# A change to a kernel

A Trainium2 kernel in Tile for eight cores. Each change is traced through the code before it is run; then its result is given, and at the end why.

## The inputs

From the reference program:

~~~python
D_MODEL = 1024
BATCH = 1
SEQ = 2048
DEPTH = 1
GRID_W = 64
CTX_LEN = 256
FOURIER_WIDTH = D_MODEL // 4
FOURIER_GROUPS = 4
FOURIER_GROUP_DIM = FOURIER_WIDTH // FOURIER_GROUPS
RET_WIDTH = D_MODEL - FOURIER_WIDTH
RET_HEADS = 6
RET_V_DIM = RET_WIDTH // RET_HEADS
RET_QK_DIM = RET_V_DIM // 2
RET_QK_WIDTH = RET_HEADS * RET_QK_DIM
RET_CHUNK = 128
ROPE_BASE = 10000.0
D_FF = -(-8 * D_MODEL // (3 * 256)) * 256
PROJ_WIDTH = FOURIER_WIDTH + 2 * RET_QK_WIDTH + 2 * RET_WIDTH
LN_EPS = 1e-6
DEEPNORM_ALPHA = (2.0 * DEPTH) ** 0.25
DEEPNORM_BETA = (8.0 * DEPTH) ** -0.25
kernel_name = "hymba_fnet_retnet_deepnorm_dit"
F32 = jnp.float32
_first_inputs = setup_float32
_narrow_inputs = setup_float32
~~~

The reference program's inputs, by name, type and shape, before any split over the cores:

~~~text
x: bfloat16 [1, 2048, 1024]
c: bfloat16 [1, 1024]
ctx: bfloat16 [1, 256, 1024]
c_ctx: bfloat16 [1024]
w_mod: bfloat16 [1, 1024, 6144]
b_mod: bfloat16 [1, 6144]
w_in: bfloat16 [1, 1024, 2560]
w_out: bfloat16 [1, 1024, 1024]
decay_fwd: bfloat16 [1, 6]
decay_bwd: bfloat16 [1, 6]
ln1_g: bfloat16 [1, 1024]
ln1_b: bfloat16 [1, 1024]
w_ffn_gate: bfloat16 [1, 1024, 2816]
w_ffn_up: bfloat16 [1, 1024, 2816]
w_ffn_down: bfloat16 [1, 2816, 1024]
ln2_g: bfloat16 [1, 1024]
ln2_b: bfloat16 [1, 1024]
~~~

## The kernel

This version passes the check below. Parts that the changes do not touch are left out, as marked.

~~~python
import numpy as np
import ml_dtypes
from contextlib import ExitStack
import concourse.bass as bass
import concourse.tile as tile
from concourse import mybir
from concourse.libnrt import PhysicalAddress, get_dma_mask_from_physical, logical_to_physical_core_id
BF = mybir.dt.bfloat16
F32 = mybir.dt.float32
ACTF = mybir.ActivationFunctionType
ALU = mybir.AluOpType
ALPHA = 2.0 ** 0.25
EPS = 1e-6
GROUPS = [list(range(8))]
NB = ml_dtypes.bfloat16
def input_shard_spec():
    return {"x": (None, ("core_a", "core_b", "hbm"), None)}
def _tables():
    N = 2048
    n = np.arange(1024)
    dft = np.zeros((8, 8, 128, 512), np.float64)
    for i in range(8):
# ... lines 23 to 65 left out
    ident = np.eye(128)
    return (dft.astype(NB), cb.astype(NB), rope.astype(NB).reshape(8, 128, 512), small.astype(NB), ident.astype(NB))
def kernel(tc, ins, outs):
# ... lines 69 to 71 left out
    dft_d = nc.inline_tensor(dft_np, name="dft_tab")
# ... lines 73 to 79 left out
    V, A, G, T, S = nc.vector, nc.scalar, nc.gpsimd, nc.tensor, nc.sync
    E = mybir.EngineType
    IO = dict(allow_small_or_imprecise_dtypes=True)
    with ExitStack() as es:
        P = es.enter_context(tc.sbuf_pool(name="persist", bufs=1))
        PS = es.enter_context(tc.psum_pool(name="ps", bufs=1))
        W2 = es.enter_context(tc.sbuf_pool(name="ffnw", bufs=1))
        es.enter_context(tc.manual_schedule(engines={E.PE, E.DVE, E.Activation, E.Pool, E.SP}))
        def ps(tag, shape=(128, 512), dt=F32):
            return PS.tile(list(shape), dt, name=tag, tag=tag, bufs=4 if tag == "y" else 2)
        ident = P.tile([128, 128], BF, name="ident")
        ident32 = P.tile([16, 16], F32, name="ident32")
        x_sb = [P.tile([128, 1024], BF, name=f"x{t}") for t in range(2)]
        mixT = P.tile([128, 8, 256], BF, name="mixT")
        modT = P.tile([128, 16, 2], F32, name="modT")
        mod2T = P.tile([128, 16], F32, name="mod2T")
        gt2b = P.tile([128, 1024], BF, name="gt2b")
        x1 = [P.tile([128, 1024], BF, name=f"x1_{t}") for t in range(2)]
        u2T = P.tile([128, 8, 256], BF, name="u2T")
        eps_t = P.tile([128, 1], F32, name="eps")
        eps_a = P.tile([128, 1], F32, name="epsa")
        mhalf = P.tile([128, 6], F32, name="mhalf")
        sel = P.tile([8, 4, 128], BF, name="sel")
        gtb = P.tile([8, 512], BF, name="gtb")
        mall2 = P.tile([8, 512], F32, name="mall2")
        ph1 = ExitStack()
        Bp = ph1.enter_context(tc.sbuf_pool(name="phB", bufs=1))
        phA = ExitStack()
        Q = phA.enter_context(tc.sbuf_pool(name="phA", bufs=1))
        ctx_sb = [Q.tile([128, 1024], BF, name=f"ctx{t}") for t in range(2)]
        hat_ = Q.tile([128, 2, 1024], BF, name="hatx", tag="hat", bufs=1)
        hat = [hat_[:, t, :] for t in range(2)]
        wctx = Q.tile([128, 8, 288], BF, name="wctx")
        c_sb = Q.tile([16, 128], BF, name="c_sb")
        zeros = mixT[:, 0:2, :].rearrange("p a b -> p (a b)")
        ones = P.tile([1, 32], BF, name="ones")
        wm1 = Q.tile([128, 8, 256], BF, name="wm1", tag="w256", bufs=3)
        bm1 = Q.tile([1, 256], BF, name="bm1")
        rope = Q.tile([128, 2, 2, 2, 64], BF, name="rope")
        small = Bp.tile([128, 126], BF, name="small")
        lgin = Bp.tile([128, 12], BF, name="lgin")
        bm2 = Q.tile([1, 512], BF, name="bm2")
        cbt = Bp.tile([128, 2, 128], BF, name="cbt")
        msg = Bp.tile([128, 1376], BF, name="msg")
        recv = Bp.tile([128, 8, 1376], BF, name="recv")
# ... lines 125 to 129 left out
        A.dma_start(out=c_sb[0:8, :], in_=ins["c"][0].rearrange("(k p) -> k p", p=128))
        A.dma_start(out=c_sb[8:16, :], in_=ins["c_ctx"][:].rearrange("(k p) -> k p", p=128))
        A.dma_start(out=ident[:], in_=ident_d[:, :])
        S.dma_start(out=x_sb[0][:], in_=x_d[0:128, :])
        S.dma_start(out=x_sb[1][:], in_=x_d[128:256, :])
        A.preload_act_table_set("natural_log_exp_and_others")
        pid = nc.sync.partition_id()
        pidg = nc.gpsimd.partition_id()
        S.dma_start(out=wm1[:], in_=wm_v[:, :, bass.ds(pid * 256, 256)])
        S.dma_start(out=bm1[:], in_=ins["b_mod"][:, bass.ds(pid * 256, 256)])
        S.dma_start(out=ident32[:], in_=ident32_d[:, :])
        sc_sb = Bp.tile([128, 8, 32], BF, name="sc_sb")
        mrow = Q.tile([128, 64], F32, name="mrow")
# ... lines 143 to 149 left out
        def warm(tag, n, cols=512):
            p_ = ps(tag)
            for _ in range(n):
                T.matmul(p_[:, 0:cols], lhsT=zeros[:, 0:128], rhs=zeros[:, 0:cols], start=True, stop=True)
        def load_w(name, c0, n):
            t_ = Q.tile([128, 8, n], BF, name=name, tag="w256" if n == 256 else "wp", bufs=3 if n == 256 else 2)
            S.dma_start(out=t_[:], in_=w_in_v[:, :, c0:c0 + n])
            return t_
        def load_w768(t_, c0, i):
            S.dma_start(out=t_[:, :, i * 384:(i + 1) * 384], in_=w_in_v[:, :, c0 + i * 384:c0 + (i + 1) * 384])
            return t_[:, :, i * 384:(i + 1) * 384]
        wk = load_w("wk", 640, 384)
        S.dma_start(out=lgin[:, 0:6], in_=ins["decay_fwd"][:, :].to_broadcast([128, 6]))
        S.dma_start(out=lgin[:, 6:12], in_=ins["decay_bwd"][:, :].to_broadcast([128, 6]))
        S.dma_start(out=small[:], in_=small_d[bass.ds(pid, 1)].rearrange("o p c -> (o p) c"))
        S.dma_start(out=rope[:].rearrange("p a b c d -> p (a b c d)"),
                    in_=rope_d[bass.ds(pid, 1)].rearrange("o p c -> (o p) c"))
        zpos = Bp.tile([128, 2, 2], F32, name="zpos")
        G.iota(zpos[:, 0, :], [[-128, 2]], base=255, channel_multiplier=-1, **IO)
        G.iota(zpos[:, 1, :], [[128, 2]], base=0, channel_multiplier=1, **IO)
        ex = Q.tile([128, 256], F32, name="ex")
        G.iota(ex[0:64, :], [[1, 256]], base=1, channel_multiplier=0, **IO)
        G.iota(ex[64:128, :], [[-1, 256]], base=256, channel_multiplier=0, **IO)
        rel = Q.tile([128, 3, 128], F32, name="rel")
        G.iota(rel[:, 0:2, :], [[128, 2], [1, 128]], base=0, channel_multiplier=-1, **IO)
        G.iota(rel[:, 2, :], [[-1, 128]], base=128, channel_multiplier=1, **IO)
        relA = Q.tile([128, 128], F32, name="relA")
        relB = Q.tile([128, 128], F32, name="relB")
        G.tensor_scalar(out=relA[:], in0=rel[:, 0, :], scalar1=0.0, scalar2=None, op0=ALU.max)
        G.tensor_scalar(out=relB[:], in0=rel[:, 0, :], scalar1=-1.0, scalar2=0.0, op0=ALU.mult, op1=ALU.max)
        def stats(st, hh, src):
            V.bn_stats(out=st[:, hh, :], in_=src)
        def new_st(tag, n=2):
            st = P.tile([128, n, 6], F32, name="st" + tag, tag=f"st{n}", bufs=4)
            mv = P.tile([128, 2], F32, name="mv" + tag, tag="mv", bufs=4)
            rs = P.tile([128, 1], F32, name="rs" + tag, tag="rs", bufs=4)
            return st, mv, rs
        def aggr_ln(st, mv, rs, eps=None):
            V.bn_aggr(out=mv[:], in_=st[:].rearrange("p a b -> p (a b)"))
            A.activation(out=rs[:], in_=mv[:, 1:2], func=ACTF.Ln, bias=(eps_t if eps is None else eps)[:])
            A.activation(out=rs[:], in_=rs[:], func=ACTF.Exp, scale=-0.5)
        def aggr_pow(st, mv, rs, eps):
            V.bn_aggr(out=mv[:], in_=st[:].rearrange("p a b -> p (a b)"))
            V.tensor_scalar_add(rs[:], mv[:, 1:2], eps)
            G.tensor_tensor(out=rs[:], in0=rs[:], in1=mhalf[:, 0:1], op=ALU.pow)
        def normalize(dst, src, mv, rs):
            V.tensor_scalar(out=dst, in0=src, scalar1=mv[:, 0:1], scalar2=rs[:], op0=ALU.subtract, op1=ALU.mult)
        def halves(tl):
            return tl[:, 0:512], tl[:, 512:1024]
        e_sb = Q.tile([128, 2, 8], F32, name="e_sb")
        mall = Q.tile([16, 256], F32, name="mall")
        trp = {}
        def transposes(nm, src, t):
            for half in range(2):
                if t == 0:
                    trp[nm, half] = ps("y", (128, 4, 256), BF)
                for k in range(4):
                    T.transpose(trp[nm, half][:, k, t * 128:(t + 1) * 128],
                                src[:, (half * 4 + k) * 128:(half * 4 + k + 1) * 128], ident[:])
        def modulate(nm, dst, ci):
            for kk in range(8):
                src = trp[nm, kk // 4][:, kk % 4, :]
                if kk >= 4:
                    A.activation(out=dst[:, kk, :], in_=src, func=ACTF.Identity,
                                 bias=modT[:, kk, ci:ci + 1], scale=modT[:, 8 + kk, ci:ci + 1])
                else:
                    V.tensor_scalar(out=dst[:, kk, :], in0=src, scalar1=modT[:, 8 + kk, ci:ci + 1],
                                    scalar2=modT[:, kk, ci:ci + 1], op0=ALU.mult, op1=ALU.add)
        lg = Bp.tile([128, 12], F32, name="lg")
        lt1 = Bp.tile([128, 12], F32, name="lt1")
        lgp = Bp.tile([128, 6], F32, name="lgp")
        lgs = Bp.tile([128, 6], F32, name="lgs")
        zt = Bp.tile([128, 2, 2, 6], F32, name="zt")
        wcmb = Bp.tile([128, 9, 6], F32, name="wcmb")
        xiT = Bp.tile([128, 6, 256], BF, name="xiT")
        D = Bp.tile([128, 6, 2, 256], BF, name="Dmask")
        diag = Bp.tile([128, 54, 64], BF, name="diag")
        dup = Bp.tile([128, 2, 64], BF, name="dup")
        def mask_off(h):
            A.activation(out=D[:, h, 0, 128:256], in_=rel[:, 1, :], func=ACTF.Exp, scale=lg[:, h:h + 1])
            A.activation(out=D[:, h, 1, 0:128], in_=rel[:, 2, :], func=ACTF.Exp, scale=lg[:, 6 + h:7 + h])
        def mask_diag(h, n):
            A.activation(out=D[:, h:h + n, 0, 0:128], in_=tm[:, h:h + n, :], func=ACTF.Exp)
        def xi_head(h):
            A.activation(out=xiT[:, h, :], in_=ex[:], func=ACTF.Exp, scale=lgp[:, h:h + 1])
        diag_todo = [(s_, h) for h in range(6) for s_ in range(9)]
        def diags(n, eng=G):
            for _ in range(min(n, len(diag_todo))):
                s_, h = diag_todo.pop(0)
                eng.tensor_scalar(out=diag[:, s_ * 6 + h, :], in0=dup[:, 0, :], scalar1=wcmb[:, s_, h:h + 1], scalar2=None, op0=ALU.mult)
        with tc.collective(replica_groups=GROUPS, shared_outs=[mall[:]], sems=1) as cc:
            warm("y", 7)
            pc = ps("b", (128, 2, 8), BF)
            T.transpose(pc[:].rearrange("p a b -> p (a b)"), c_sb[:], ident[0:16, 0:16])
            A.activation(out=e_sb[:], in_=pc[:], func=ACTF.Exp, scale=-1.0)
            A.activation(out=e_sb[:], in_=e_sb[:], func=ACTF.Ln, bias=1.0)
            A.activation(out=e_sb[:], in_=e_sb[:], func=ACTF.Exp, scale=-1.0)
            warm("y", 6)
            st0, st1 = new_st("x0"), new_st("x1")
            stats(st0[0], 0, x_sb[0][:, 0:512])
            stats(st0[0], 1, x_sb[0][:, 512:1024])
            aggr_ln(*st0)
            V.tensor_tensor(out=sc_sb[:, :, 0:2].rearrange("p k c -> p c k"), in0=pc[:], in1=e_sb[:], op=ALU.mult)
            stats(st1[0], 0, x_sb[1][:, 0:512])
            normalize(hat[0], x_sb[0][:], st0[1], st0[2])
            stats(st1[0], 1, x_sb[1][:, 512:1024])
            def gemv(p_, n, w, bias):
                for k in range(8):
                    for j in range(4):
                        T.matmul(p_[32 * j:32 * j + 32, 0:n], lhsT=sc_sb[:, k, :], rhs=w(k, j), start=k == 0, stop=False)
                for j in range(4):
                    T.matmul(p_[32 * j:32 * j + 32, 0:n], lhsT=ones[:], rhs=bias[:, j * n:(j + 1) * n], start=False, stop=True)
            def bcast(dst, src, rows, n, sem):
                inc = 0
                for j in range(4):
                    inc += cc.remote_dma_broadcast_einops(dst[:, j * n:(j + 1) * n], src[32 * j:32 * j + rows, :],
                                                          remote_sem=sem, repeat="R p f -> S (R p) f")
                cc.wait_inc(sem, inc, acquire=[dst[:]])
            pm = ps("a")
            gemv(pm, 64, lambda k, j: wm1[:, k, 64 * j:64 * j + 64], bm1)
# ... lines 270 to 276 left out
            wvt = Q.tile([128, 8, 768], BF, name="wvt", tag="wv", bufs=1)
# ... lines 278 to 282 left out
        wf = load_w("wf", 0, 256)
        wq = load_w("wq", 256, 384)
        wm2 = []
        for i in range(2):
            t_ = Q.tile([128, 8, 256], BF, name=f"wm2_{i}", tag="w256", bufs=3)
            S.dma_start(out=t_[:], in_=wm_v[:, :, bass.ds(pid * 512 + 2048 + 256 * i, 256)])
            wm2.append(t_)
        S.dma_start(out=bm2[:], in_=ins["b_mod"][:, bass.ds(pid * 512 + 2048, 512)])
        wgt_ = Q.tile([128, 8, 768], BF, name="wgt", tag="wv", bufs=1)
        wgt = []
        def big(name, shape):
            return W2.tile(shape, BF, name=name, tag="fw", bufs=4)
        tm = W2.tile([128, 16, 128], F32, name="dtmp", tag="fw", bufs=4)
        dft = big("dft", [128, 8, 512])
# ... lines 297 to 302 left out
        V.tensor_copy(out=modT[:, 0:8, :].rearrange("p (r j) c -> p j r c", j=2), in_=pmt[:, :, 0:4, :])
        V.tensor_scalar_add(modT[:, 8:16, :].rearrange("p (r j) c -> p j r c", j=2), pmt[:, :, 4:8, :], 1.0)
        uT = Q.tile([128, 8, 256], BF, name="uT")
# ... lines 306 to 308 left out
        V.tensor_scalar(out=lt1[:], in0=lgin[:], scalar1=-1.0, scalar2=None, op0=ALU.mult)
        V.tensor_tensor(out=lt1[:], in0=lgin[:], in1=lt1[:], op=ALU.min)
        A.activation(out=lt1[:], in_=lt1[:], func=ACTF.Exp)
        A.activation(out=lt1[:], in_=lt1[:], func=ACTF.Ln, bias=1.0)
        V.tensor_scalar(out=lg[:], in0=lgin[:], scalar1=0.0, scalar2=None, op0=ALU.min)
        V.tensor_tensor(out=lg[:], in0=lg[:], in1=lt1[:], op=ALU.subtract)
        V.tensor_copy(out=lgp[0:64, :], in_=lg[0:64, 0:6])
        V.tensor_copy(out=lgp[64:128, :], in_=lg[64:128, 6:12])
# ... lines 317 to 320 left out
        V.tensor_tensor(out=wcmb[:], in0=lgs[:].unsqueeze(1).to_broadcast([128, 9, 6]),
                        in1=small[:, 0:54].rearrange("p (s h) -> p s h", s=9), op=ALU.mult)
        A.activation(out=wcmb[:], in_=wcmb[:], func=ACTF.Exp)
        V.tensor_tensor(out=wcmb[:], in0=wcmb[:], in1=small[:, 54:108].rearrange("p (s h) -> p s h", s=9), op=ALU.mult)
# ... lines 325 to 328 left out
        A.activation(out=zt[:], in_=zt[:], func=ACTF.Exp)
        def proj_mm(wt, ts, n, tag="a"):
            p_ = [ps(tag) for _ in ts]
            for k in range(8):
                for i, t in enumerate(ts):
                    T.matmul(p_[i][:, 0:n], lhsT=uT[:, k, t * 128:(t + 1) * 128], rhs=wt[:, k, :], start=k == 0, stop=k == 7)
            return p_
        def rope_raw(psrc, nm):
            raw = Q.tile([128, 384], BF, name="raw" + nm, tag="raw", bufs=2)
            A.copy(out=raw[:], in_=psrc[:, 0:384])
            return raw
        def do_rope(raw, t, qk, nm):
            t1 = Q.tile([128, 6, 64], BF, name="rt1" + nm, tag="rt1", bufs=2)
            t2 = Q.tile([128, 6, 2, 2, 16], BF, name="rt2" + nm, tag="rt2", bufs=2)
            r = Bp.tile([128, 6, 64], BF, name="r" + nm)
            raw3 = raw[:].rearrange("p (h e) -> p h e", h=6)
            V.tensor_tensor(out=t1[:], in0=raw3, in1=rope[:, t, qk, 0, :].unsqueeze(1).to_broadcast([128, 6, 64]), op=ALU.mult)
            raw5 = raw[:].rearrange("p (h a b e) -> p h a b e", h=6, a=2, b=2)
            sn = rope[:, t, qk, 1, :].rearrange("p (a b e) -> p a b e", a=2, b=2)
            for b in range(2):
                V.tensor_tensor(out=t2[:, :, :, b, :], in0=raw5[:, :, :, 1 - b, :],
                                in1=sn[:, :, b, :].unsqueeze(1).to_broadcast([128, 6, 2, 16]), op=ALU.mult)
            V.tensor_tensor(out=r[:].rearrange("p h e -> p (h e)"), in0=t1[:].rearrange("p h e -> p (h e)"),
                            in1=t2[:].rearrange("p h a b e -> p (h a b e)"), op=ALU.add)
            return r
        k_r, kz = [], []
        def k_side(raw, t):
            k_r.append(do_rope(raw, t, 1, f"k{t}"))
            z_ = Bp.tile([128, 6, 2, 64], BF, name=f"kz{t}")
            for d in range(2):
                V.tensor_tensor(out=z_[:, :, d, :], in0=k_r[t][:],
                                in1=zt[:, d, t, :].unsqueeze(2).to_broadcast([128, 6, 64]), op=ALU.mult)
            kz.append(z_)
        with tc.collective(replica_groups=GROUPS, shared_outs=[recv[:], mall2[:]], sems=2) as cc:
            pk = proj_mm(wk, (0, 1), 384)
            raws = [rope_raw(pk[t], f"k{t}") for t in range(2)]
            for j in range(3):
                G.tensor_copy(out=wctx[:, :, 64 * j:64 * j + 64], in_=wk[:, :, bass.ds(((pidg * 3 + j) // 4) * 64, 64)])
            k_side(raws[0], 0)
            diags(6)
            G.tensor_copy(out=wctx[:, :, 192:288], in_=wvt[:, :, bass.ds(pidg * 96, 96)])
            for i in range(2):
                wgt.append(load_w768(wgt_, 1792, i))
            S.dma_start(out=cbt[:], in_=cb_d[:, :, :])
            diags(34)
            v_sb = [Bp.tile([128, 768], BF, name=f"v{t}") for t in range(2)]
            cst_ = [new_st("c0"), new_st("c1")]
            for i in range(2):
                for t in range(2):
                    p_, = proj_mm(wv[i], (t,), 384, "b")
                    A.copy(out=v_sb[t][:, i * 384:(i + 1) * 384], in_=p_[:, 0:384])
                    mask_off(2 * i + t)
                    if i == 0 and t == 0:
                        stats(cst_[0][0], 0, ctx_sb[0][:, 0:512])
                        stats(cst_[0][0], 1, ctx_sb[0][:, 512:1024])
                        V.bn_aggr(out=cst_[0][1][:], in_=cst_[0][0][:].rearrange("p a b -> p (a b)"))
                        k_side(raws[1], 1)
                        stats(cst_[1][0], 0, ctx_sb[1][:, 0:512])
                        stats(cst_[1][0], 1, ctx_sb[1][:, 512:1024])
                        V.bn_aggr(out=cst_[1][1][:], in_=cst_[1][0][:].rearrange("p a b -> p (a b)"))
                    if i == 1:
                        A.activation(out=cst_[t][2][:], in_=cst_[t][1][:, 1:2], func=ACTF.Ln, bias=eps_t[:])
                        A.activation(out=cst_[t][2][:], in_=cst_[t][2][:], func=ACTF.Exp, scale=-0.5)
                        normalize(ctx_sb[t][:], ctx_sb[t][:], cst_[t][1], cst_[t][2])
            for h in range(4):
                xi_head(h)
            for t in range(2):
                transposes("c", ctx_sb[t], t)
            zu = Bp.tile([128, 4, 3], F32, name="zu")
            zum = Bp.tile([128, 4, 6], F32, name="zum")
            ztf = zt[:].rearrange("p d t h -> p (d t) h")
            ucT = Q.tile([128, 8, 256], BF, name="ucT", tag="hat", bufs=1)
            modulate("c", ucT, 1)
            for j in range(3):
                V.tensor_tensor(out=zum[:], in0=ztf,
                                in1=small[:, 108 + 6 * j:114 + 6 * j].unsqueeze(1).to_broadcast([128, 4, 6]), op=ALU.mult)
                V.tensor_reduce(out=zu[:, :, j:j + 1], in_=zum[:], op=ALU.add, axis=mybir.AxisListType.X)
            p_, = proj_mm(wf, (0,), 256, "b")
            A.copy(out=msg[:, 864:1120], in_=p_[:, 0:256])
            for h in range(6):
                A.activation(out=tm[:, h, :], in_=relB[:], func=ACTF.Identity, scale=lg[:, 6 + h:7 + h])
            for i, r in enumerate((0, 1, 6, 7)):
                V.tensor_copy(out=sel[:, i, :], in_=ident[0:8, r:r + 1].to_broadcast([8, 128]))
            pcs = [ps("y"), ps("y")]
            for k in range(8):
                for t in range(2):
                    T.matmul(pcs[t][:, 0:288], lhsT=ucT[:, k, t * 128:(t + 1) * 128], rhs=wctx[:, k, :], start=k == 0, stop=k == 7)
            kcz, vc = [], []
            for t in range(2):
                kcz.append(Bp.tile([128, 3, 2, 64], BF, name=f"kcz{t}"))
            for t in range(2):
                z_ = kcz[t]
                for d in range(2):
                    V.tensor_tensor(out=z_[:, :, d, :], in0=pcs[t][:, 0:192].rearrange("p (j e) -> p j e", j=3),
                                    in1=zu[:, 2 * d + t, :].unsqueeze(2).to_broadcast([128, 3, 64]), op=ALU.mult)
                v_ = Bp.tile([128, 96], BF, name=f"vc{t}")
                A.copy(out=v_[:], in_=pcs[t][:, 192:288])
                vc.append(v_)
            p_, = proj_mm(wf, (1,), 256, "b")
            A.copy(out=msg[:, 1120:1376], in_=p_[:, 0:256])
            for h in range(6):
                V.scalar_tensor_tensor(out=tm[:, h, :], in0=relA[:], scalar=lg[:, h:h + 1], in1=tm[:, h, :], op0=ALU.mult, op1=ALU.add)
            for h in (4, 5):
                xi_head(h)
                mask_off(h)
            mask_diag(0, 6)
            pkv = [ps("a"), ps("a")]
            for h in range(6):
                dst = pkv[h // 4][:, (h % 4) * 128:(h % 4 + 1) * 128]
                for t in range(2):
                    T.matmul(dst, lhsT=kz[t][:, h].rearrange("p a b -> p (a b)"), rhs=v_sb[t][:, h * 128:(h + 1) * 128],
                             start=t == 0, stop=t == 1)
            for j in range(3):
                for t in range(2):
                    T.matmul(pkv[1][:, 256 + 32 * j:288 + 32 * j], lhsT=kcz[t][:, j].rearrange("p a b -> p (a b)"),
                             rhs=vc[t][:, 32 * j:32 * j + 32], start=t == 0, stop=t == 1)
            V.tensor_copy(out=msg[:, 0:512], in_=pkv[0][:])
            A.copy(out=msg[:, 512:864], in_=pkv[1][:, 0:352])
            inc = cc.remote_dma_broadcast_einops(recv[:], msg[:], remote_sem=cc.sems[0], repeat="R p f -> S p R f")
            cc.wait_inc(cc.sems[0], inc, acquire=[recv[:]])
            q_r = []
            qkT = Bp.tile([128, 2, 3, 256], BF, name="qkT")
            def qk_transpose(i, src, tag="b"):
                pt = ps(tag, (128, 4, 256), BF)
                for pr in range(3):
                    for t in range(2):
                        T.transpose(pt[:, pr, t * 128:(t + 1) * 128],
                                    src[t][:, 2 * pr:2 * pr + 2, :].rearrange("p h e -> p (h e)"), ident[:])
                A.copy(out=qkT[:, i], in_=pt[:, 0:3, :])
            qk_transpose(1, k_r, "y")
            for t in range(2):
                p_, = proj_mm(wq, (t,), 384, "b")
                raw = rope_raw(p_, f"q{t}")
                q_r.append(do_rope(raw, t, 0, f"q{t}"))
            pm2 = ps("a")
            gemv(pm2, 128, lambda k, j: wm2[j // 2][:, k, 128 * (j % 2):128 * (j % 2) + 128], bm2)
            mrow2 = Q.tile([128, 128], F32, name="mrow2")
            A.copy(out=mrow2[:], in_=pm2[:, 0:128])
            bcast(mall2, mrow2, 1, 128, cc.sems[1])
        G.tensor_copy(out=dft[0:1, 0, 0:1], in_=ident[0:1, 0:1])
        S.dma_start(out=dft[:], in_=dft_d[bass.ds(pid, 1)].rearrange("o a p c -> p (o a) c"))
        for i in range(2):
            G.tensor_copy(out=wo[i][0:1, 0, 0:1], in_=ident[0:1, 0:1])
            S.dma_start(out=wo[i][:], in_=wo_v[:, 4 * i:4 * i + 4, :])
        V.tensor_copy(out=D[:, :, 1, 128:256], in_=D[:, :, 0, 0:128])
        sg = [Bp.tile([128, 768], BF, name=f"sg{t}") for t in range(2)]
        def gate_proj(i, t):
            p_, = proj_mm(wgt[i], (t,), 384, "a")
            A.activation(out=sg[t][:, i * 384:(i + 1) * 384], in_=p_[:, 0:384], func=ACTF.Silu)
        A.preload_act_table_set("silu_and_others")
        diags(14)
        V.tensor_scalar(out=gtb[:], in0=mall2[:], scalar1=1.0 / ALPHA, scalar2=None, op0=ALU.mult)
        diags(54, V)
        gt1b = Bp.tile([128, 1024], BF, name="gt1b")
        def gt_mm(i, tag):
            pp = [ps(tag) for hh in range(2)]
            for hh in range(2):
                T.matmul(pp[hh][:], lhsT=sel[:, 2 * i + hh, :], rhs=gtb[:], start=True, stop=True)
            return pp
        def gt_copy(pp, dst):
            for hh in range(2):
                A.copy(out=dst[:, hh * 512:(hh + 1) * 512], in_=pp[hh][:])
        gate_proj(0, 0)
        qk_transpose(0, q_r)
        gate_proj(0, 1)
        def scores(h2, tag):
            pp = [ps(tag, (128, 2, 256)) for b in range(2)]
            for l in range(2):
                for b in range(2):
                    T.matmul(pp[b][:, l, :], lhsT=qkT[64 * b:64 * b + 64, 1, h2, l * 128:(l + 1) * 128],
                             rhs=qkT[64 * b:64 * b + 64, 0, h2, :], start=True, stop=True)
            for b in range(2):
                V.tensor_tensor(out=D[:, 2 * h2 + b], in0=pp[b][:], in1=D[:, 2 * h2 + b], op=ALU.mult)
        q3T = Bp.tile([128, 6, 256], BF, name="q3T")
        q3v = q3T[:].rearrange("p (m b) r -> p b m r", b=2)
        xiv = xiT[:].rearrange("p (m b) r -> p b m r", b=2)
        def cross_q(m0, mn, tag):
            pp = [ps(tag, (128, 2, 256)) for b in range(2)]
            for m in range(mn):
                for b in range(2):
                    T.matmul(pp[b][:, m, :], lhsT=dup[64 * b:64 * b + 64].rearrange("p a b -> p (a b)"),
                             rhs=qkT[64 * b:64 * b + 64, 0, m0 + m, :], start=True, stop=True)
            for b in range(2):
                V.tensor_tensor(out=q3v[:, b, m0:m0 + mn], in0=pp[b][:, 0:mn, :], in1=xiv[:, b, m0:m0 + mn], op=ALU.mult)
        scores(0, "b")
        scores(1, "y")
        scores(2, "y")
        gate_proj(1, 0)
        gt_copy(gt_mm(0, "y"), gt1b)
        cross_q(0, 2, "b")
        gate_proj(1, 1)
        pmt2 = ps("a", (128, 4, 8))
        for j in range(4):
            T.transpose(pmt2[:, j, :], mall2[:, j * 128:(j + 1) * 128], ident32[0:8, 0:8])
        V.tensor_copy(out=mod2T[:, 0:8].rearrange("p (r j) -> p j r", j=4), in_=pmt2[:, :, 2:4])
        V.tensor_scalar_add(mod2T[:, 8:16].rearrange("p (r j) -> p j r", j=4), pmt2[:, :, 4:6], 1.0)
        cross_q(2, 1, "b")
        A.preload_act_table_set("natural_log_exp_and_others")
        y = [[ps("y"), ps("y")] for t in range(2)]
        for t in range(2):
            for h in range(6):
                for l in range(2):
                    T.matmul(y[t][h // 4][:, (h % 4) * 128:(h % 4 + 1) * 128], lhsT=D[:, h, l, t * 128:(t + 1) * 128],
                             rhs=v_sb[l][:, h * 128:(h + 1) * 128], start=l == 0 and h % 4 == 0, stop=False)
        def fold_wo(eng, ks):
            for k in ks:
                eng.tensor_tensor(out=wo[k // 4][:, k % 4, :], in0=wo[k // 4][:, k % 4, :], in1=gt1b[:], op=ALU.mult)
        phA.close()
        Q = ph1.enter_context(tc.sbuf_pool(name="phC", bufs=1, reuse_waits="tile"))
        fw = []
        def load_ffn(gi, a_):
            S.dma_start(out=a_[:, 0], in_=wg_v[:, :, gi * 256:(gi + 1) * 256])
            S.dma_start(out=a_[:, 1], in_=wu_v[:, :, gi * 256:(gi + 1) * 256])
            fw.append(a_)
        lnb1 = Q.tile([128, 2, 1024], BF, name="lnb1")
        for i, nme in enumerate(["ln1_g", "ln1_b"]):
            S.dma_start(out=lnb1[:, i, :], in_=ins[nme][:, :].to_broadcast([128, 1024]))
        for gi in range(4):
            load_ffn(gi, big("g0", [128, 2, 8, 256]) if gi == 0 else Q.tile([128, 2, 8, 256], BF, name=f"g{gi}"))
        fold_wo(G, (2, 3, 7))
        cst = Q.tile([128, 8, 96], BF, name="cst")
        V.tensor_copy(out=cst[:], in_=recv[:, :, 768:864])
        cst_f = cst[:].rearrange("p a b -> p (a b)")
        fp = Q.tile([128, 2, 4, 512], BF, name="fpm")
        S_sb = Q.tile([128, 768], BF, name="S_sb")
        for h in range(6):
            if h % 2:
                continue
            pS = [ps("a"), ps("b")]
            for s in range(9):
                for hh in (h, h + 1):
                    rhs = recv[:, s, hh * 128:(hh + 1) * 128] if s < 8 else cst_f[:, hh * 128:(hh + 1) * 128]
                    for d in range(2):
                        src = slice(64 * (d ^ (hh % 2)), 64 * (d ^ (hh % 2)) + 64)
                        T.matmul(pS[hh % 2][64 * d:64 * d + 64, 0:128], lhsT=diag[src, s * 6 + hh, :],
                                 rhs=rhs[src, :], start=s == 0, stop=s == 8)
            for hh in (h, h + 1):
                A.copy(out=S_sb[:, hh * 128:(hh + 1) * 128], in_=pS[hh % 2][:, 0:128])
        V.tensor_tensor(out=fp[:, 0], in0=recv[:, 0:4, 864:1376], in1=recv[:, 4:8, 864:1376], op=ALU.add)
        V.tensor_tensor(out=fp[:, 1], in0=recv[:, 0:4, 864:1376], in1=recv[:, 4:8, 864:1376], op=ALU.subtract)
        fold_wo(V, (0, 1, 4, 5, 6))
        yg = [Q.tile([128, 768], BF, name=f"yg{t}") for t in range(2)]
        ss = [Q.tile([128, 6], F32, name=f"ss{t}") for t in range(2)]
        def ysl(t, h):
            return y[t][h // 4][:, (h % 4) * 128:(h % 4 + 1) * 128]
# ... lines 574 to 577 left out
        for t in range(2):
            for h in range(6):
                junk = Q.tile([128, 128], F32, name="junk", tag="junk", bufs=2)
                A.activation(out=junk[:], in_=ysl(t, h), func=ACTF.Square, scale=128.0 ** -0.5, accum_out=ss[t][:, h:h + 1])
            A.activation(out=ss[t][:], in_=ss[t][:], func=ACTF.Ln, bias=eps_t[:])
            A.activation(out=ss[t][:], in_=ss[t][:], func=ACTF.Exp, scale=-0.5)
        pf = []
        for ct in range(2):
# ... lines 586 to 591 left out
            a_sb = Q.tile([128, 2, 2, 128], BF, name=f"a_sb{ct}")
            A.copy(out=a_sb[:].rearrange("p a b c -> p (a b c)"), in_=p_[:])
            pf.append(a_sb)
        def gate_y(t):
            for h in range(6):
                V.scalar_tensor_tensor(out=yg[t][:, h * 128:(h + 1) * 128], in0=ysl(t, h),
                                       scalar=ss[t][:, h:h + 1], in1=sg[t][:, h * 128:(h + 1) * 128], op0=ALU.mult, op1=ALU.mult)
        def mix_y(t):
            pt = [ps(tag, (128, 8, 128), BF) for tag in "ab"]
            for h in range(6):
                T.transpose(pt[h // 3][:, h % 3, :], yg[t][:, h * 128:(h + 1) * 128], ident[:])
            A.copy(out=mixT[:, 2:5, t * 128:(t + 1) * 128], in_=pt[0][:, 0:3, :])
            V.tensor_copy(out=mixT[:, 5:8, t * 128:(t + 1) * 128], in_=pt[1][:, 0:3, :])
        gate_y(0)
        mix_y(0)
        for ct in range(2):
            p2 = ps("b", (128, 2, 128))
            for cs in range(2):
                T.matmul(p2[:], lhsT=cbt[:, cs, :], rhs=pf[ct][:, :, cs, :], start=cs == 0, stop=cs == 1)
            V.tensor_copy(out=mixT[:, ct, :].rearrange("p (m q) -> p q m", q=2), in_=p2[:])
        gate_y(1)
        def affine(pz, st, tag, pool, lnb, dst, n=1, done=None, act=True):
            if act:
                aggr_ln(*st, eps_a)
            else:
                aggr_pow(*st, EPS / (ALPHA * ALPHA))
            nm = P.tile([128, 1], F32, name="nm" + tag, tag="nm", bufs=4)
            w = 512 // n
            sl = [slice(i * w, (i + 1) * w) for i in range(n)]
            z = [pool.tile([128, 512], BF, name="zn", tag="zn", bufs=4) for hh in range(2)]
# ... lines 622 to 630 left out
            for i in range(n):
# ... lines 632 to 635 left out
                V.tensor_tensor(out=dst(1, i), in0=z[1][:, sl[i]], in1=lnb[:, 1, hs], op=ALU.add)
        def out_mm(pz, res, terms, n, after=None):
            for c0, cw in [(0, 512), (512, 512)] if n == 1 else [(512, 256), (0, 512), (768, 256)]:
                p_ = pz[c0 // 512][:, c0 % 512:c0 % 512 + cw]
                T.matmul(p_, lhsT=ident[:], rhs=res[:, c0:c0 + cw], start=True, stop=False)
                for j, (l_, r_) in enumerate(terms):
                    T.matmul(p_, lhsT=l_, rhs=r_[:, c0:c0 + cw], start=False, stop=j == len(terms) - 1)
                if after:
                    after(c0, p_)
# ... lines 645 to 650 left out
        def ln1_a(t, st):
            su = new_st(f"u{t}")
            affine(pzs[t], st, f"a{t}", Q, lnb1, lambda hh, i: x1[t][:, hh * 512:(hh + 1) * 512],
                   done=lambda: stats(su[0], 0, x1[t][:, 0:512]), act=t == 0)
            stats(su[0], 1, x1[t][:, 512:1024])
            if t == 0:
                aggr_ln(*su)
            else:
                aggr_pow(*su, EPS)
            return su
        def ln1_b(t, su):
            h_ = Q.tile([128, 1024], BF, name=f"xh2_{t}")
            pt = [ps("y", (128, 4, 128), BF) for hh in range(2)]
            for hh in range(2):
                normalize(h_[:, hh * 512:(hh + 1) * 512], x1[t][:, hh * 512:(hh + 1) * 512], su[1], su[2])
                for k in range(4 * hh, 4 * hh + 4):
                    T.transpose(pt[hh][:, k % 4, :], h_[:, k * 128:(k + 1) * 128], ident[:])
            return pt
        def ln1_c(t, pt):
            for k in range(8):
                if k >= 4:
                    A.activation(out=u2T[:, k, t * 128:(t + 1) * 128], in_=pt[1][:, k % 4, :], func=ACTF.Identity,
                                 bias=mod2T[:, k:k + 1], scale=mod2T[:, 8 + k:9 + k])
                else:
                    V.tensor_scalar(out=u2T[:, k, t * 128:(t + 1) * 128], in0=pt[0][:, k, :], scalar1=mod2T[:, 8 + k:9 + k],
                                    scalar2=mod2T[:, k:k + 1], op0=ALU.mult, op1=ALU.add)
        def ffn_mm(gi, c0, n):
            pg, pu = ps("a", (128, 2, 256)), ps("b", (128, 2, 256))
            for p_, w_ in ((pg, fw[gi][:, 0]), (pu, fw[gi][:, 1])):
                for sub in range(2):
                    for k in range(8):
                        T.matmul(p_[:, sub, 0:n], lhsT=w_[:, k, sub * 128:(sub + 1) * 128], rhs=u2T[:, k, c0:c0 + n],
                                 start=k == 0, stop=k == 7)
            return pg, pu
        def ffn_act(gi, c0, n, pp):
            s_ = W2.tile([128, 2, 256], BF, name="fs", tag="fs", bufs=2)
            A.activation(out=s_[:, :, 0:n], in_=pp[0][:, :, 0:n], func=ACTF.Silu)
            V.tensor_tensor(out=hT[:, 2 * gi:2 * gi + 2, c0:c0 + n], in0=pp[1][:, :, 0:n], in1=s_[:, :, 0:n], op=ALU.mult)
        hT = W2.tile([128, 22, 256], BF, name="hT")
        s0, s1 = new_st("p0", 3), new_st("p1")
# ... lines 691 to 712 left out
        R = es.enter_context(tc.sbuf_pool(name="phase2", bufs=1, reuse_waits="tile"))
        wd = [R.tile([128, 2, 1024], BF, name=f"wd{i}") for i in range(11)]
        lnb2 = R.tile([128, 2, 1024], BF, name="lnb2")
        def load_wd(i):
            S.dma_start(out=wd[i][:], in_=wd_v[:, 2 * i:2 * i + 2, :])
        def fold_wd(i):
            for j in range(2):
                V.tensor_tensor(out=wd[i][:, j, :], in0=wd[i][:, j, :], in1=gt2b[:], op=ALU.mult)
# ... lines 721 to 738 left out
        oall = [[R.tile([128, 8, 512 // npcs[t]], BF, name=f"oall{t}{pc}") for pc in range(2 * npcs[t])] for t in range(2)]
        o_ = [[R.tile([128, 512 // npcs[t]], BF, name=f"o{t}{pc}") for pc in range(2 * npcs[t])] for t in range(2)]
        with tc.collective(replica_groups=GROUPS, shared_outs=[oall[t][hh][:] for t in range(2) for hh in range(2 * npcs[t])], sems=6) as cc:
            for t in range(2):
                pz = [ps("y"), ps("y")]
                st = new_st(f"o{t}", 2 + t)
                blk = []
                def block_stats(c0, p_):
                    stats(st[0], len(blk), p_)
                    blk.append(c0)
# ... lines 749 to 752 left out
                for arm in tc.SwitchCoreId([E.Pool, E.SP], n=256):
                    r = arm.logical % 8
                    if r == 0 and t == 0:
                        cc.wait_entry_barrier(synchronizes=[oall[0][0][:]])
                    for pc in range(2 * npc):
                        w = 512 // npc
                        sl = slice(pc * w, (pc + 1) * w)
                        sem = cc.sems[2 * t + pc]
                        if r == 0:
                            S.dma_start(out=out_v[t][:, 0, sl], in_=o_[t][pc][:])
                            cc.wait_inc(sem, 80, acquire=[oall[t][pc][:]])
                            S.dma_start(out=out_v[t][:, 1:8, sl], in_=oall[t][pc][:, 1:8, :])
                        else:
# ... lines 766 to 770 left out
~~~

## The check

Each version is built for the chip and then run in the instruction-level simulator with its race detector on. The run must end, and the outputs must be finite and agree with the reference within bounds. A version can fail by a data race, a semaphore race, a deadlock, NaN or inf, wrong values, a read of memory that it has not written, or a refusal by the build. The simulator fills memory that was never written with NaN and refuses most reads of bytes that still belong to an earlier tile. Tile gives a tile its slot at its first write; tiles of one tag take their slots in the order in which the code first writes them, while other ready work may be reordered; a deadlock over slots is found when the kernel is built. The race detector takes semaphore waits and drains, with what follows from them, as order. Queue order serves between TensorE's matmuls and transposes, except in the row-tile case below; on another engine it does not order a compute instruction's write after an earlier compute instruction's read, whatever the distance. It also counts as data races, when nothing orders them, two engines on one PSUM bank and 32-partition quadrant, reads included; two matmuls from different row tiles of one tiling mode into one bank and quadrant; and two Pool instructions in which different Q7 cores both read or both write the same 16 partitions, the cores being counted from each operand's start partition. A wait on an engine's compute instruction covers its earlier compute instructions. Most reads of SBUF or PSUM bytes last written under another tensor's name are refused, padding included.

## Change 1, to the kernel above

~~~diff
--- before.py
+++ after.py
@@ -232,11 +232,10 @@
             A.activation(out=D[:, h:h + n, 0, 0:128], in_=tm[:, h:h + n, :], func=ACTF.Exp)
         def xi_head(h):
             A.activation(out=xiT[:, h, :], in_=ex[:], func=ACTF.Exp, scale=lgp[:, h:h + 1])
-        diag_todo = [(s_, h) for h in range(6) for s_ in range(9)]
-        def diags(n, eng=G):
-            for _ in range(min(n, len(diag_todo))):
-                s_, h = diag_todo.pop(0)
-                eng.tensor_scalar(out=diag[:, s_ * 6 + h, :], in0=dup[:, 0, :], scalar1=wcmb[:, s_, h:h + 1], scalar2=None, op0=ALU.mult)
+        def diags(s0, s1):
+            n = (s1 - s0) * 6
+            G.tensor_tensor(out=diag[:, s0 * 6:s1 * 6, :], in0=dup[:, 0, :].unsqueeze(1).to_broadcast([128, n, 64]),
+                            in1=wcmb[:, s0:s1, :].rearrange("p s h -> p (s h)").unsqueeze(2).to_broadcast([128, n, 64]), op=ALU.mult)
         with tc.collective(replica_groups=GROUPS, shared_outs=[mall[:]], sems=1) as cc:
             warm("y", 7)
             pc = ps("b", (128, 2, 8), BF)
@@ -352,61 +351,79 @@
                             in1=t2[:].rearrange("p h a b e -> p (h a b e)"), op=ALU.add)
             return r
         k_r, kz = [], []
-        def k_side(raw, t):
-            k_r.append(do_rope(raw, t, 1, f"k{t}"))
+        def k_scaled(t):
             z_ = Bp.tile([128, 6, 2, 64], BF, name=f"kz{t}")
             for d in range(2):
-                V.tensor_tensor(out=z_[:, :, d, :], in0=k_r[t][:],
+                G.tensor_tensor(out=z_[:, :, d, :], in0=k_r[t][:],
                                 in1=zt[:, d, t, :].unsqueeze(2).to_broadcast([128, 6, 64]), op=ALU.mult)
             kz.append(z_)
+        qkT = Bp.tile([128, 2, 3, 256], BF, name="qkT")
+        def qk_transpose(i, src, tag="b"):
+            pt = ps(tag, (128, 4, 256), BF)
+            for pr in range(3):
+                for t in range(2):
+                    T.transpose(pt[:, pr, t * 128:(t + 1) * 128],
+                                src[t][:, 2 * pr:2 * pr + 2, :].rearrange("p h e -> p (h e)"), ident[:])
+            A.copy(out=qkT[:, i], in_=pt[:, 0:3, :])
+        sg = [Bp.tile([128, 768], BF, name=f"sg{t}") for t in range(2)]
+        def gate_proj(i, t):
+            p_, = proj_mm(wgt[i], (t,), 384, "a")
+            A.copy(out=sg[t][:, i * 384:(i + 1) * 384], in_=p_[:, 0:384])
+        v_sb = [Bp.tile([128, 768], BF, name=f"v{t}") for t in range(2)]
+        cst_ = [new_st("c0"), new_st("c1")]
+        def ctx_stats(t):
+            stats(cst_[t][0], 0, ctx_sb[t][:, 0:512])
+            stats(cst_[t][0], 1, ctx_sb[t][:, 512:1024])
+            aggr_ln(*cst_[t])
+        def v_proj(i, t):
+            p_, = proj_mm(wv[i], (t,), 384, "b")
+            A.copy(out=v_sb[t][:, i * 384:(i + 1) * 384], in_=p_[:, 0:384])
+        def f_proj(t):
+            p_, = proj_mm(wf, (t,), 256, "b")
+            A.copy(out=msg[:, 864 + 256 * t:1120 + 256 * t], in_=p_[:, 0:256])
+        zu = Bp.tile([128, 4, 3], F32, name="zu")
+        zum = Bp.tile([128, 4, 6], F32, name="zum")
+        ztf = zt[:].rearrange("p d t h -> p (d t) h")
+        mrow2 = Q.tile([1, 512], F32, name="mrow2")
         with tc.collective(replica_groups=GROUPS, shared_outs=[recv[:], mall2[:]], sems=2) as cc:
             pk = proj_mm(wk, (0, 1), 384)
             raws = [rope_raw(pk[t], f"k{t}") for t in range(2)]
             for j in range(3):
                 G.tensor_copy(out=wctx[:, :, 64 * j:64 * j + 64], in_=wk[:, :, bass.ds(((pidg * 3 + j) // 4) * 64, 64)])
-            k_side(raws[0], 0)
-            diags(6)
+            diags(0, 3)
+            diags(3, 6)
             G.tensor_copy(out=wctx[:, :, 192:288], in_=wvt[:, :, bass.ds(pidg * 96, 96)])
             for i in range(2):
                 wgt.append(load_w768(wgt_, 1792, i))
             S.dma_start(out=cbt[:], in_=cb_d[:, :, :])
-            diags(34)
-            v_sb = [Bp.tile([128, 768], BF, name=f"v{t}") for t in range(2)]
-            cst_ = [new_st("c0"), new_st("c1")]
-            for i in range(2):
-                for t in range(2):
-                    p_, = proj_mm(wv[i], (t,), 384, "b")
-                    A.copy(out=v_sb[t][:, i * 384:(i + 1) * 384], in_=p_[:, 0:384])
-                    mask_off(2 * i + t)
-                    if i == 0 and t == 0:
-                        stats(cst_[0][0], 0, ctx_sb[0][:, 0:512])
-                        stats(cst_[0][0], 1, ctx_sb[0][:, 512:1024])
-                        V.bn_aggr(out=cst_[0][1][:], in_=cst_[0][0][:].rearrange("p a b -> p (a b)"))
-                        k_side(raws[1], 1)
-                        stats(cst_[1][0], 0, ctx_sb[1][:, 0:512])
-                        stats(cst_[1][0], 1, ctx_sb[1][:, 512:1024])
-                        V.bn_aggr(out=cst_[1][1][:], in_=cst_[1][0][:].rearrange("p a b -> p (a b)"))
-                    if i == 1:
-                        A.activation(out=cst_[t][2][:], in_=cst_[t][1][:, 1:2], func=ACTF.Ln, bias=eps_t[:])
-                        A.activation(out=cst_[t][2][:], in_=cst_[t][2][:], func=ACTF.Exp, scale=-0.5)
-                        normalize(ctx_sb[t][:], ctx_sb[t][:], cst_[t][1], cst_[t][2])
-            for h in range(4):
-                xi_head(h)
+            v_proj(0, 0)
+            ctx_stats(0)
+            mask_off(0)
+            k_r.append(do_rope(raws[0], 0, 1, "k0"))
+            k_scaled(0)
+            v_proj(0, 1)
+            ctx_stats(1)
+            mask_off(1)
+            normalize(ctx_sb[0][:], ctx_sb[0][:], cst_[0][1], cst_[0][2])
+            normalize(ctx_sb[1][:], ctx_sb[1][:], cst_[1][1], cst_[1][2])
+            k_r.append(do_rope(raws[1], 1, 1, "k1"))
+            k_scaled(1)
+            v_proj(1, 0)
+            mask_off(2)
             for t in range(2):
                 transposes("c", ctx_sb[t], t)
-            zu = Bp.tile([128, 4, 3], F32, name="zu")
-            zum = Bp.tile([128, 4, 6], F32, name="zum")
-            ztf = zt[:].rearrange("p d t h -> p (d t) h")
             ucT = Q.tile([128, 8, 256], BF, name="ucT", tag="hat", bufs=1)
             modulate("c", ucT, 1)
+            diags(6, 9)
             for j in range(3):
                 V.tensor_tensor(out=zum[:], in0=ztf,
                                 in1=small[:, 108 + 6 * j:114 + 6 * j].unsqueeze(1).to_broadcast([128, 4, 6]), op=ALU.mult)
                 V.tensor_reduce(out=zu[:, :, j:j + 1], in_=zum[:], op=ALU.add, axis=mybir.AxisListType.X)
-            p_, = proj_mm(wf, (0,), 256, "b")
-            A.copy(out=msg[:, 864:1120], in_=p_[:, 0:256])
+            v_proj(1, 1)
+            f_proj(0)
             for h in range(6):
                 A.activation(out=tm[:, h, :], in_=relB[:], func=ACTF.Identity, scale=lg[:, 6 + h:7 + h])
+            mask_off(3)
             for i, r in enumerate((0, 1, 6, 7)):
                 V.tensor_copy(out=sel[:, i, :], in_=ident[0:8, r:r + 1].to_broadcast([8, 128]))
             pcs = [ps("y"), ps("y")]
@@ -415,23 +432,16 @@
                     T.matmul(pcs[t][:, 0:288], lhsT=ucT[:, k, t * 128:(t + 1) * 128], rhs=wctx[:, k, :], start=k == 0, stop=k == 7)
             kcz, vc = [], []
             for t in range(2):
-                kcz.append(Bp.tile([128, 3, 2, 64], BF, name=f"kcz{t}"))
-            for t in range(2):
-                z_ = kcz[t]
+                z_ = Bp.tile([128, 3, 2, 64], BF, name=f"kcz{t}")
                 for d in range(2):
                     V.tensor_tensor(out=z_[:, :, d, :], in0=pcs[t][:, 0:192].rearrange("p (j e) -> p j e", j=3),
                                     in1=zu[:, 2 * d + t, :].unsqueeze(2).to_broadcast([128, 3, 64]), op=ALU.mult)
+                kcz.append(z_)
                 v_ = Bp.tile([128, 96], BF, name=f"vc{t}")
                 A.copy(out=v_[:], in_=pcs[t][:, 192:288])
                 vc.append(v_)
-            p_, = proj_mm(wf, (1,), 256, "b")
-            A.copy(out=msg[:, 1120:1376], in_=p_[:, 0:256])
-            for h in range(6):
-                V.scalar_tensor_tensor(out=tm[:, h, :], in0=relA[:], scalar=lg[:, h:h + 1], in1=tm[:, h, :], op0=ALU.mult, op1=ALU.add)
-            for h in (4, 5):
-                xi_head(h)
-                mask_off(h)
-            mask_diag(0, 6)
+            f_proj(1)
+            xi_head(0)
             pkv = [ps("a"), ps("a")]
             for h in range(6):
                 dst = pkv[h // 4][:, (h % 4) * 128:(h % 4 + 1) * 128]
@@ -446,39 +456,30 @@
             A.copy(out=msg[:, 512:864], in_=pkv[1][:, 0:352])
             inc = cc.remote_dma_broadcast_einops(recv[:], msg[:], remote_sem=cc.sems[0], repeat="R p f -> S p R f")
             cc.wait_inc(cc.sems[0], inc, acquire=[recv[:]])
+            G.tensor_copy(out=dft[0:1, 0, 0:1], in_=ident[0:1, 0:1])
+            S.dma_start(out=dft[:], in_=dft_d[bass.ds(pid, 1)].rearrange("o a p c -> p (o a) c"))
+            qk_transpose(1, k_r, "y")
             q_r = []
-            qkT = Bp.tile([128, 2, 3, 256], BF, name="qkT")
-            def qk_transpose(i, src, tag="b"):
-                pt = ps(tag, (128, 4, 256), BF)
-                for pr in range(3):
-                    for t in range(2):
-                        T.transpose(pt[:, pr, t * 128:(t + 1) * 128],
-                                    src[t][:, 2 * pr:2 * pr + 2, :].rearrange("p h e -> p (h e)"), ident[:])
-                A.copy(out=qkT[:, i], in_=pt[:, 0:3, :])
-            qk_transpose(1, k_r, "y")
+            for h in range(6):
+                V.scalar_tensor_tensor(out=tm[:, h, :], in0=relA[:], scalar=lg[:, h:h + 1], in1=tm[:, h, :], op0=ALU.mult, op1=ALU.add)
             for t in range(2):
                 p_, = proj_mm(wq, (t,), 384, "b")
                 raw = rope_raw(p_, f"q{t}")
+                if t == 0:
+                    mask_diag(0, 6)
                 q_r.append(do_rope(raw, t, 0, f"q{t}"))
+            mask_off(4)
+            mask_off(5)
+            V.tensor_copy(out=D[:, :, 1, 128:256], in_=D[:, :, 0, 0:128])
             pm2 = ps("a")
             gemv(pm2, 128, lambda k, j: wm2[j // 2][:, k, 128 * (j % 2):128 * (j % 2) + 128], bm2)
-            mrow2 = Q.tile([128, 128], F32, name="mrow2")
-            A.copy(out=mrow2[:], in_=pm2[:, 0:128])
-            bcast(mall2, mrow2, 1, 128, cc.sems[1])
-        G.tensor_copy(out=dft[0:1, 0, 0:1], in_=ident[0:1, 0:1])
-        S.dma_start(out=dft[:], in_=dft_d[bass.ds(pid, 1)].rearrange("o a p c -> p (o a) c"))
+            for j in range(4):
+                V.tensor_copy(out=mrow2[:, 128 * j:128 * j + 128], in_=pm2[32 * j:32 * j + 1, 0:128])
+            inc = cc.remote_dma_broadcast_einops(mall2[:], mrow2[:], remote_sem=cc.sems[1], repeat="R p f -> S (R p) f")
+            cc.wait_inc(cc.sems[1], inc, acquire=[mall2[:]])
         for i in range(2):
             G.tensor_copy(out=wo[i][0:1, 0, 0:1], in_=ident[0:1, 0:1])
             S.dma_start(out=wo[i][:], in_=wo_v[:, 4 * i:4 * i + 4, :])
-        V.tensor_copy(out=D[:, :, 1, 128:256], in_=D[:, :, 0, 0:128])
-        sg = [Bp.tile([128, 768], BF, name=f"sg{t}") for t in range(2)]
-        def gate_proj(i, t):
-            p_, = proj_mm(wgt[i], (t,), 384, "a")
-            A.activation(out=sg[t][:, i * 384:(i + 1) * 384], in_=p_[:, 0:384], func=ACTF.Silu)
-        A.preload_act_table_set("silu_and_others")
-        diags(14)
-        V.tensor_scalar(out=gtb[:], in0=mall2[:], scalar1=1.0 / ALPHA, scalar2=None, op0=ALU.mult)
-        diags(54, V)
         gt1b = Bp.tile([128, 1024], BF, name="gt1b")
         def gt_mm(i, tag):
             pp = [ps(tag) for hh in range(2)]
@@ -489,6 +490,8 @@
             for hh in range(2):
                 A.copy(out=dst[:, hh * 512:(hh + 1) * 512], in_=pp[hh][:])
         gate_proj(0, 0)
+        for h in (1, 2):
+            xi_head(h)
         qk_transpose(0, q_r)
         gate_proj(0, 1)
         def scores(h2, tag):
@@ -514,16 +517,15 @@
         scores(1, "y")
         scores(2, "y")
         gate_proj(1, 0)
-        gt_copy(gt_mm(0, "y"), gt1b)
+        for h in (3, 4, 5):
+            xi_head(h)
         cross_q(0, 2, "b")
         gate_proj(1, 1)
-        pmt2 = ps("a", (128, 4, 8))
-        for j in range(4):
-            T.transpose(pmt2[:, j, :], mall2[:, j * 128:(j + 1) * 128], ident32[0:8, 0:8])
-        V.tensor_copy(out=mod2T[:, 0:8].rearrange("p (r j) -> p j r", j=4), in_=pmt2[:, :, 2:4])
-        V.tensor_scalar_add(mod2T[:, 8:16].rearrange("p (r j) -> p j r", j=4), pmt2[:, :, 4:6], 1.0)
+        A.preload_act_table_set("silu_and_others")
+        for t in range(2):
+            A.activation(out=sg[t][:], in_=sg[t][:], func=ACTF.Silu)
+        A.preload_act_table_set("natural_log_exp_and_others")
         cross_q(2, 1, "b")
-        A.preload_act_table_set("natural_log_exp_and_others")
         y = [[ps("y"), ps("y")] for t in range(2)]
         for t in range(2):
             for h in range(6):
@@ -545,7 +547,7 @@
             S.dma_start(out=lnb1[:, i, :], in_=ins[nme][:, :].to_broadcast([128, 1024]))
         for gi in range(4):
             load_ffn(gi, big("g0", [128, 2, 8, 256]) if gi == 0 else Q.tile([128, 2, 8, 256], BF, name=f"g{gi}"))
-        fold_wo(G, (2, 3, 7))
+        V.tensor_scalar(out=gtb[:], in0=mall2[:], scalar1=1.0 / ALPHA, scalar2=None, op0=ALU.mult)
         cst = Q.tile([128, 8, 96], BF, name="cst")
         V.tensor_copy(out=cst[:], in_=recv[:, :, 768:864])
         cst_f = cst[:].rearrange("p a b -> p (a b)")
@@ -566,7 +568,9 @@
                 A.copy(out=S_sb[:, hh * 128:(hh + 1) * 128], in_=pS[hh % 2][:, 0:128])
         V.tensor_tensor(out=fp[:, 0], in0=recv[:, 0:4, 864:1376], in1=recv[:, 4:8, 864:1376], op=ALU.add)
         V.tensor_tensor(out=fp[:, 1], in0=recv[:, 0:4, 864:1376], in1=recv[:, 4:8, 864:1376], op=ALU.subtract)
+        fold_wo(G, (2, 3, 7))
         fold_wo(V, (0, 1, 4, 5, 6))
+        gt_copy(gt_mm(0, "a"), gt1b)
         yg = [Q.tile([128, 768], BF, name=f"yg{t}") for t in range(2)]
         ss = [Q.tile([128, 6], F32, name=f"ss{t}") for t in range(2)]
         def ysl(t, h):
@@ -602,7 +606,12 @@
                 T.transpose(pt[h // 3][:, h % 3, :], yg[t][:, h * 128:(h + 1) * 128], ident[:])
             A.copy(out=mixT[:, 2:5, t * 128:(t + 1) * 128], in_=pt[0][:, 0:3, :])
             V.tensor_copy(out=mixT[:, 5:8, t * 128:(t + 1) * 128], in_=pt[1][:, 0:3, :])
+        pmt2 = ps("b", (128, 4, 8))
+        for j in range(4):
+            T.transpose(pmt2[:, j, :], mall2[:, j * 128:(j + 1) * 128], ident32[0:8, 0:8])
         gate_y(0)
+        V.tensor_copy(out=mod2T[:, 0:8].rearrange("p (r j) -> p j r", j=4), in_=pmt2[:, :, 2:4])
+        V.tensor_scalar_add(mod2T[:, 8:16].rearrange("p (r j) -> p j r", j=4), pmt2[:, :, 4:6], 1.0)
         mix_y(0)
         for ct in range(2):
             p2 = ps("b", (128, 2, 128))
~~~

### Trace

1. The diff, in order.
 - `diags` becomes one Pool `tensor_tensor` per range of `s`, writing `diag[:, s0*6:s1*6, :]` from `dup` and `wcmb`.
 - `k_side` becomes `do_rope` on VectorE plus `k_scaled` on Pool (`kz`). `qkT`, `qk_transpose`, `sg`, `gate_proj`, `v_sb`, `cst_`, `zu`, `zum`, `mrow2` move up. `gate_proj` now evacuates with `A.copy`.
 - The first collective's body is reordered: v, ctx statistics, masks, transposes, f projections (tags "a", "b", "y").
 - `kcz` is allocated inside its own loop, and `xi_head`, `mask_diag`, `mask_off(4/5)` and the `D` copy move.
 - The `dft` touch and DMA move into the collective (tag "fw").
 - `mrow2` becomes `[1, 512]`, with four VectorE copies and one broadcast on `cc.sems[1]`.
 - Silu is done in place on `sg` after all four gate projections.
 - `gtb` is written after `phA.close()`. `fold_wo(G, ...)` moves below `fp`, and `gt_copy(gt_mm(0, "a"), gt1b)` moves below both folds.
 - `pmt2` moves near `gate_y(0)`, on tag "b".

2. Does the new `diags` fill the same 54 slices? The calls are (0,3), (3,6), (6,9), with n = 18 each, so slices 0–17, 18–35 and 36–53. Flattening `wcmb[:, s0:s1, :]` as `(s h)` gives index s*6+h, the index that `diag[src, s * 6 + hh, :]` reads. Operands are all SBUF, so Pool's lack of PSUM access is not touched. All operands span the same 128 partitions, so each Q7 core works on its own 16. Complete.

3. Is `kz` written before `pkv` reads it? `k_r.append(...)` for t=0 precedes `k_scaled(0)`, and t=1 precedes `k_scaled(1)`. Both precede the `pkv` loop. The engine moved from VectorE to Pool, and the RAW edge from `k_r[t]` on VectorE is a tile dependency that Tile tracks. `kz[0]` and `kz[1]` are appended in order.

4. Context path: `ctx_stats(0)` and `ctx_stats(1)` run `aggr_ln` before the two `normalize` calls, and `transposes("c", ...)` comes after both. `raws[0]` and `raws[1]` fill the two "raw" slots. Both are consumed by `do_rope` before the q projections take the tag's third and fourth tiles. `zu` is written in the j loop before `kcz` uses it. `msg` columns: f at 864–1119 (t=0) and 1120–1375 (t=1), `pkv` at 0–511 and 512–863; all 1376 are covered before the broadcast.

5. Masks. Are all parts of `D` written before `scores` multiplies them? `mask_off` runs for 0, 1, 2, 3, then 4 and 5; each writes `[h,0,128:256]` and `[h,1,0:128]`. `tm[:, h]` gets the relB term for six heads, then the relA term, then `mask_diag(0, 6)` in the q loop at t=0. After that `V.tensor_copy(out=D[:, :, 1, 128:256], in_=D[:, :, 0, 0:128])` fills the last block. `xi_head` runs for 0; then 1, 2; then 3, 4, 5, all issued before `cross_q(0, 2, "b")`, which needs heads 0–3. Nothing is missing.

6. Tag "fw" has 4 slots. The printed first writes are `tm` (relB loop), `dft` (touch on Pool), `wo[0]`, `wo[1]`, then `g0`. Moving the `dft` touch up still leaves it after `tm`. `g0`, the fifth, needs `tm` released, and the last `tm` reader is `mask_diag`, earlier in the code. The lines that create `wo` are left out, so their pool is not asserted here.

7. The second broadcast. `mrow2` is one partition of 512 fp32, written from `pm2[32*j:32*j+1, 0:128]` for j=0..3, covering columns 0–511. All four copies are VectorE reads of PSUM, fp32, legal. One broadcast on `cc.sems[1]` is followed by one `wait_inc` with its own `inc`. The destination is 8 rows by 512 of `mall2`, as before. The tile grows from 512 to 2048 bytes per partition, a small growth.

8. `sg`: `gate_proj` for (0,0), (0,1), (1,0), (1,1) fills both 384-column halves for both t, and then the in-place Silu reads all 768 columns. Complete.

9. Now `gt1b`. It is `Bp.tile([128, 1024], BF, name="gt1b")`. The old order was `gt_copy(gt_mm(0, "y"), gt1b)` before the y matmuls, then `fold_wo(G, (2, 3, 7))`, then `fold_wo(V, ...)`. The old `gt_copy` is removed. In the new order the text reads:
 `fold_wo(G, (2, 3, 7))`
 `fold_wo(V, (0, 1, 4, 5, 6))`
 `gt_copy(gt_mm(0, "a"), gt1b)`
 `fold_wo` executes `eng.tensor_tensor(out=wo[k // 4][:, k % 4, :], in0=..., in1=gt1b[:], op=ALU.mult)`. First trip: k=2 on Pool reads all 1024 columns of `gt1b`; a middle one, k=7 on Pool, and the last, k=6 on VectorE, read the same.

10. Could another line write `gt1b` first? Among the printed lines `gt1b` appears at its creation, in `fold_wo`, and in the `gt_copy` call. `gt_copy` is a definition whose only call on this tile is the moved one. The lines left out between creation and the folds are none: the stretch from `gt1b = Bp.tile(...)` to `fold_wo(V, ...)` is printed whole.

11. Could the scheduler put the write first? Dependencies follow the traced order: the folds read, and the later ScalarE copy overwrites, so the edge between them is write-after-read and holds the copy behind the folds. Nothing makes the folds wait for the copy. So eight multiplies take `gt1b` bytes that no instruction wrote under that name. The tile also has no slot before its first write, so the first read meets a tile without data however it is reported.

12. Remaining places. `gtb` is written by VectorE after the `mall2` acquire and before `gt_mm`. `sel` is written in the collective. `pmt2` on "b" takes transposes of `mall2` with `ident32[0:8, 0:8]`; its readers follow `gate_y(0)` and precede `mix_y(0)`, which needs "b" as well, and two slots exist. No second fault appears there.

13. Weighing. The one definite fault is the unwritten `gt1b` read by both folds. It holds on every schedule, since the only writer comes after the readers. If the read were let through, NaN would follow in `wo` and the output, but the read itself is met first. A refusal or slot deadlock raised by the builder for the same read is the remaining doubt. The forecast is a failure by reading memory never written.

Verdict before the run: it reads memory that it has not written, or goes out of bounds (chance of passing: 3 in 100).

### Result

The version read memory that it had not written, or went out of bounds.

~~~text
concourse.bass_interp.WorkerFailure: Worker process crashed during simulation: 6 (exit code 1), 7 (exit code 1), 8 (exit code 1)
Worker 6 raised RuntimeError: Attempt to read data for sbuf tensor gt1b_710 (id: 112) accessed memory that's uninitialized
(The other workers' errors are in this exception's `raised`, and on stderr.)
~~~

## Trying a fix

Steps 9 to 11 found it: `gt1b_710` (id 112), named by worker 6, is the `gt1b` that both folds read; workers 7 and 8 show only exit codes. A repair must place the write before both `fold_wo` calls yet after `gtb`.

~~~diff
--- before.py
+++ after.py
@@ -569,7 +569,7 @@
         V.tensor_tensor(out=fp[:, 0], in0=recv[:, 0:4, 864:1376], in1=recv[:, 4:8, 864:1376], op=ALU.add)
         V.tensor_tensor(out=fp[:, 1], in0=recv[:, 0:4, 864:1376], in1=recv[:, 4:8, 864:1376], op=ALU.subtract)
+        gt_copy(gt_mm(0, "a"), gt1b)
         fold_wo(G, (2, 3, 7))
         fold_wo(V, (0, 1, 4, 5, 6))
-        gt_copy(gt_mm(0, "a"), gt1b)
         yg = [Q.tile([128, 768], BF, name=f"yg{t}") for t in range(2)]
         ss = [Q.tile([128, 6], F32, name=f"ss{t}") for t in range(2)]
~~~

The two ScalarE copies fill all 1024 columns of `gt1b`, and all eight folds now depend on them. TensorE and ScalarE keep their orders, since the folds use neither. `gtb` is written earlier on VectorE and the two "a" slots are freed by the `S_sb` copies, so no cycle appears. The tiles are unchanged, so space should hold. The remaining risk is a later fault hidden by the stopped run, or the extra bf16 rounding of `sg` before Silu. Chance of passing: 86 in 100.

The patched version passed the check.

The run confirms that the copies ahead of the folds satisfy the check; the patched version was not run on a chip. The patch cures the fault: each wait it adds is one that the product needs. It gives up only the folds' freedom to start before the gate copy, a freedom that fed them no data. The same line could also stand directly after the write of `gtb`, before the state matmuls; that place was not run.

## Why change 1 failed

The check refuses most reads of SBUF bytes that no instruction has written, the folds' among them, and Tile takes dependencies from the traced order, so a copy placed after its readers cannot feed them. Before the change, `gt_copy(gt_mm(0, "y"), gt1b)` stood ahead of both folds.

A chip would be harmed too (not run): by the code, `wo` would be scaled by whatever those bytes held, and the gate copied afterwards would never reach it.

The trace in hindsight. The forecast was right. Steps 9, 10 and 11 decided it, and they hold. One label in step 1 is wrong: the reordered body belongs to the second collective, whose `shared_outs` are `recv` and `mall2`, not to the first, which fills `mall`; nothing in the forecast rests on it.

Step 6 left the pool of `wo` open because its lines are left out. The failing run settles step 13's remaining doubt: the kernel was built and reached simulation, so neither a build refusal nor a slot deadlock came first. The trace named no second fault, and the patched version passes with the other reordered lines kept.

To carry over. When a change moves the fill of a tile or any of its users, list every writer and every reader of that tile in the new text order. Tile orders accesses as traced, so outside a loop a writer placed after its readers becomes a write after a read and never feeds them.
